# A change to a kernel

A Trainium2 kernel in raw Bass. Each change is traced through the code before it is run; then its result is given, and at the end why.

## The inputs

From the reference program:

~~~python
D_MODEL = 1024
BATCH = 1
SEQ = 512
DEPTH = 1
HEAD_DIM = 64
N_DIFF_HEADS = 4
DIFF_V_DIM = 2 * HEAD_DIM
N_SB_HEADS = 8
DIFF_QK_WIDTH = N_DIFF_HEADS * 2 * HEAD_DIM
DIFF_V_WIDTH = N_DIFF_HEADS * DIFF_V_DIM
SB_WIDTH = N_SB_HEADS * HEAD_DIM
MIX_WIDTH = DIFF_V_WIDTH + SB_WIDTH
QKV_WIDTH = 2 * DIFF_QK_WIDTH + DIFF_V_WIDTH + 3 * SB_WIDTH
QKV_SPLITS = (DIFF_QK_WIDTH, 2 * DIFF_QK_WIDTH, 2 * DIFF_QK_WIDTH + DIFF_V_WIDTH,
              2 * DIFF_QK_WIDTH + DIFF_V_WIDTH + SB_WIDTH,
              2 * DIFF_QK_WIDTH + DIFF_V_WIDTH + 2 * SB_WIDTH)
D_FF = 2816
CONV_WIDTH = 3
N_BUCKETS = 32
MAX_DISTANCE = 128
Q_BLOCK = 128
RMS_EPS = 1e-6
MIX_WIDTH_2 = D_MODEL
NSA_HEADS = MIX_WIDTH_2 // 2 // HEAD_DIM
NSA_KV_HEADS = 2
SWA_HEADS = MIX_WIDTH_2 // 2 // HEAD_DIM
SWA_KV_HEADS = 2
CMP_BLOCK = 32
CMP_STRIDE = 16
CMP_HIDDEN = 256
SEL_BLOCK = 64
SEL_TOPK = 16
SEL_Q_CHUNK = 64
NSA_WINDOW = 512
SWA_WINDOW = 128
BAND_BLOCK = 128
N_NSA_BRANCHES = 3
def setup_inputs(seed=0):
    out = dict(first_inputs(seed))
    for name, value in second_inputs(seed + 1).items():
        if name != "x":
            out[name + "_2"] = value
    return out
def setup_inputs(seed=0):
    import zlib
    import numpy as np
    out = dict(_drawn_inputs(seed))
    spreads = {}
    factors = {'lambda_q1': 3.721,
     'lambda_k1': 2.7,
     'lambda_q2': 64.0,
     'conv_b': 6.533,
     'cmp_k_pos_2': 27.021,
     'cmp_k_b1_2': 64.0,
     'cmp_v_b1_2': 21.551,
     'swa_sinks_2': 6.992}
    for name, (base, spread) in spreads.items():
        noise = np.random.default_rng([zlib.crc32(name.encode()), seed]).standard_normal(out[name].shape)
        drawn = base * np.exp(spread * noise) if base else spread * noise
        out[name] = jnp.asarray(drawn.astype(out[name].dtype))
    for name, factor in factors.items():
        out[name] = (out[name] * factor).astype(out[name].dtype)
    return out
~~~

## The kernel

This version passes the check below. Parts that the changes do not touch are left out, as marked.

~~~python
from contextlib import ExitStack
import math
import numpy as np
import concourse.bass as bass
from concourse import mybir
F32 = mybir.dt.float32
F32R = mybir.dt.float32r
I32 = mybir.dt.int32
ALU = mybir.AluOpType
ACT = mybir.ActivationFunctionType
AX_X = mybir.AxisListType.X
P = 128
T = 512
TB = T // P
D = 1024
KC = D // P
HD = 64
# ... lines 18 to 20 left out
RING = 6
AHEAD = RING - 1
DEEP = 4
# ... lines 24 to 30 left out
CMP_BLOCK, CMP_STRIDE, CMP_HID = 32, 16, 256
NCMP = (T - CMP_BLOCK) // CMP_STRIDE + 1
# ... lines 33 to 77 left out
    order += [U_MIX + (17 + CMP_AT[name] if name in CMP_AT else MIX_AT[name]) for name in FILL2_TASKS]
    return order + [U_WO2 + j for j in WO_ORDER] + list(range(U_UP3, N_UNITS))
MIX_AT = {n: i for i, n in enumerate(("q0", "q1", "q2", "q3", "ks", "kw", "kc", "vc",
                                      "qb0", "qb1", "qb2", "qb3", "kb"))}
CMP_AT = {f"{n}{t}": 4 * s + t for s, n in enumerate(("cmp_k", "cmp_v")) for t in range(4)}
MIX_FIRST = ["ks", "kw", "q0", "q1"]
FILL2_TASKS = (["kc", "vc", "q2"] + [f"cmp_k{t}" for t in range(4)] + ["q3"]
               + [f"cmp_v{t}" for t in range(4)] + ["kb", "qb0", "qb1", "qb2", "qb3"])
ORDER = unit_order()
def fill2_unit(name):
    return U_FILL2 + FILL2_TASKS.index(name)
def chunk_unit(ci):
    return (4 if ci < 4 else 8) + ci
CHUNK_BANK = [4, 5, 7, 6] + [7 - ci % 2 for ci in range(4, 16)]
EVAC2 = [n for n in MIX_FIRST + FILL2_TASKS if n in MIX_AT]
BANK2 = {"ks": 0, "kw": 1, "q0": 2, "q1": 3, "vc": 7}
NAT_BANK = [4, 5, 7, 2]
TURN_ORDER = [[c if kind == "diff" else 4 + c for kind, c in GROUPS1], [0, 1, 2, 3, 4, 6, 5, 7]]
FILL2 = [4] * 48 + [6] * 4 + [0] + [6] * 4 + [0] + [3] * 8 + [0] + [3] * 8 + [0] + [3] * 8
FILL2 = FILL2 + [(0, 4), 0] + [(0, 4), (3, 0)] * 5 + [(3, 12), (12, 6), 6]
def fill2_steps(name):
    return sum(12 if n in CMP_AT else 24 for n in FILL2_TASKS[:FILL2_TASKS.index(name) + 1])
def filled(table, count):
    total = 0
    for n, f in enumerate(table):
        total += sum(f) if isinstance(f, tuple) else f
        if total >= count:
            return n
    raise AssertionError(count)
FILL1 = ([7] * 8 + [8] * 4) * 2 + [7] * 8 + [6] * 4 + [5] * 4 + [4] * 3
FILL1 = FILL1 + [(0, 4)] * 2 + [(3, 4)] * 4 + [(3, 12), (12, 6)]
def turn_steps(g):
    return 4 * (g + 1) + 3 * max(0, g - 1)
NEXT_LATE = {14: 46, 15: 49}
def bucket_runs():
    exact = N_BUCKETS // 2
    runs = [(b, b, b) for b in range(exact)]
    d = np.arange(exact, T)
    large = exact + (np.log(d.astype(np.float32) / exact) / math.log(MAX_DISTANCE / exact)
                     * (N_BUCKETS - exact)).astype(np.int32)
    large = np.minimum(large, N_BUCKETS - 1)
    for b in range(exact, N_BUCKETS):
        at = d[large == b]
        if len(at):
            runs.append((b, int(at[0]), int(at[-1])))
    return runs
def build(nc, weights, x_t, params, rows, table_t, bias_line, out_t):
    with ExitStack() as top:
        def sem(name):
            return top.enter_context(nc.semaphore(name))
        def sb(name, shape, dtype=F32, ctx=top):
            return ctx.enter_context(nc.sbuf_tensor(name, shape, dtype))
        row = sb("row", [P, N_ROW])
        epsc = sb("epsc", [P, 1])
        rcol = sb("rcol", [P, TB])
        sb("gap0", [P, 8])
        w_hi = sb("w_hi", [P, RING, UNIT], F32R)
        with ExitStack() as scope:
            stage = sb("stage", [P, RING, UNIT], ctx=scope)
# ... lines 137 to 149 stand in the diff
        with ExitStack() as scope:
            Y2 = sb("Y2", [P, KC, T], ctx=scope)
        H_hi = sb("H_hi", [P, KC, T], F32R)
        H_lo = sb("H_lo", [P, KC, T], F32R)
        with ExitStack() as scope:
            A = sb("A", [P, FC, T], ctx=scope)
            A_hi = sb("A_hi", [P, DEEP, T], F32R, scope)
            A_lo = sb("A_lo", [P, DEEP, T], F32R, scope)
            conv = sb("conv", [P, 2, 2, T], ctx=scope)
        with ExitStack() as scope:
            with ExitStack() as inner:
                kp_hi_flat = sb("kp_hi", [P, 2 * T], F32R, inner)
                kp_lo_flat = sb("kp_lo", [P, 2 * T], F32R, inner)
            L1 = sb("L1", [P, 2, T], ctx=scope)
            scratch = sb("scratch", [P, 2 * T], ctx=scope)
            with ExitStack() as inner:
                C = sb("C", [P, 8, T], ctx=inner)
            with ExitStack() as inner:
                K_f = sb("K_f", [P, 2, T], ctx=inner)
                QF = sb("QF", [P, 6, T], ctx=inner)
                B_f = sb("B_f", [P, T], ctx=inner)
                QB = sb("QB", [P, 4, T], ctx=inner)
            with ExitStack() as inner:
                T_hi = sb("T_hi", [P, KC, T], F32R, inner)
            QK = sb("QK", [P, 16, T], ctx=scope)
            V = sb("V", [P, 2, TB, T], ctx=scope)
            O = sb("O", [P, TB, D], ctx=scope)
            with ExitStack() as inner:
                T_lo = sb("T_lo", [P, KC, T], F32R, inner)
            strip = sb("strip", [P, 8, T], ctx=scope)
            L0 = sb("L0", [P, 2, T], ctx=scope)
            ident_r = sb("ident_r", [P, P], F32R, scope)
            mask_r = sb("mask_r", [P, P], F32R, scope)
            cdist = sb("cdist", [P, P], ctx=scope)
            kc2 = sb("kc2", [P, 64], ctx=scope)
            hid = sb("hid", [P, 2, 2, 2 * NCMP], ctx=scope)
        W, WT = sq, tmp
        line = O[0:N_DIFF, 0, 0:LINE]
        kpair = V[:, 1, 0:2, :]
        def as_windows(t):
            return t[:, 0:16 * 2 * NCMP].rearrange("p (j n) -> p j n", j=16)
        kp_hi, kp_lo = as_windows(kp_hi_flat), as_windows(kp_lo_flat)
        kp = as_windows(scratch)
        def LM(m, n):
            return (L0, L1)[m][:, n % 2, :]
        def hidden(s):
            return QF[0:2 * NCMP, 0, s * CMP_HID:(s + 1) * CMP_HID]
        HOME2 = {"ks": K_f[:, 0, :], "kw": K_f[:, 1, :], "kb": B_f[:, :], "kc": QF[:, 0, :], "vc": QF[:, 1, :]}
        for r in range(4):
            HOME2[f"q{r}"], HOME2[f"qb{r}"] = QF[:, 2 + r, :], QB[:, r, :]
        vc4 = QF[:, 0, :]
        def cmp_L(g):
            return L1[:, g, :]
        def cmp_PT(h):
            return scratch[:, bass.ts(h, P)]
        def swa_strip(h):
            home = V[:, 1, h // 2, :]
            return home[:, (h % 2) * 256:(h % 2 + 1) * 256]
        PS = top.enter_context(nc.psum_tensor("PS", [P, 8, T], F32))
        def pc(name, k, n=1):
            a, _ = PARAMS[name]
            return par[:, a + k:a + k + n]
        loaded = [sem(f"loaded{i}") for i in range(RING)]
        hi_done = sem("hi_done")
        lo_done = sem("lo_done")
        unit_done = sem("unit_done")
        x_loaded = [sem(f"x_loaded{i}") for i in range(4)]
# ... lines 217 to 222 stand in the diff
        out_done = sem("out_done")
        block = top.enter_context(nc.Block())
        y_done = [sem(f"y_done{i}") for i in range(3)]
        unit_end = {}
        _ended = 0
        for _u in range(N_UNITS):
            _last = [(U_DN1, 0), (U_DN2, 1), (U_DN3, 2)]
            _of = [i for d, i in _last if d + FC - 2 <= _u < d + FC]
            if _of:
                unit_end[_u] = (y_done[_of[0]], KC)
            else:
                _ended += 1
                unit_end[_u] = (unit_done, _ended)
        def wait_unit(eng, u):
            done, count = unit_end[u]
            eng.wait_ge(done, count)
        norm_summed = sem("norm_summed")
        norm_log = sem("norm_log")
        norm_inverse = sem("norm_inverse")
        STAT = 6
        norms = []
        class Norm:
            def __init__(self, name, at, kind, src, before=None, stay=(), order=range(KC)):
                self.name, self.at, self.src, self.before, self.stay, self.order = name, at, src, before, stay, order
                self.total = rstd[:, :] if before is None else conv[:, 0, 0, :]
                if before is None and at > 1:
                    self.ready = sem(f"{name}_ready")
                self.fold = kind == "fold"
                self.adds = KC - 1 if self.fold else KC - 3 if kind == "final" else KC - 2
                self.banks = (2, 4) if kind == "final" else (STAT, 2)
                self.passed = 1 if self.fold else 2
                for other in norms:
                    self.passed += other.passes
# ... lines 256 to 261 stand in the diff
                    self.done = sem(f"{name}_done")
                else:
                    self.scaled = sem(f"{name}_scaled")
                if kind == "post":
                    self.x_done = sem(f"{name}_x_done")
            def wait_ready(self, eng, k):
                if self.at == 1:
                    eng.wait_ge(x_loaded[k // 2] if k else x0_loaded, 16)
                elif self.before is None:
                    eng.wait_ge(self.ready, k + 1)
                else:
                    eng.wait_ge(self.before.x_done, k + 1)
            def place(self, k):
                return PS[:, k, :] if k in self.stay else self.src[:, k, :]
        n_attn_pre = Norm("attn_pre", 1, "fold", X)
        n_attn_post = Norm("attn_post", 2, "post", QK, stay=(KC - 1,))
        n_ffn_pre = Norm("ffn_pre", 3, "fold", X, n_attn_post)
        n_ffn_post = Norm("ffn_post", 4, "post", Y2, stay=[k for k in range(KC) if k not in MOVED])
        n_ffn1 = Norm("ffn1", 5, "fold", X, n_ffn_post)
        n_mix = Norm("mix", 6, "fold", X)
        n_ffn2 = Norm("ffn2", 7, "fold", X, order=WO_ORDER)
        n_final = Norm("final", 8, "final", X)
        def halves():
            return [slice(0, T // 2), slice(T // 2, T)]
        def act_square(act, n, k, src):
            if k >= 2:
                act.wait_ge(n.added, max(1, k - 2))
            if n.fold or k < KC - 1:
                act.activation(sq[:, k % 2, :], src, ACT.Square).then_inc(n.squared, 1)
            else:
                for cols in halves():
                    act.activation(sq[:, k % 2, cols], src[:, cols], ACT.Square).then_inc(n.squared, 1)
        def dve_add(dve, n, k):
            dve.wait_ge(n.squared, k + 1)
            if k >= 2:
# ... lines 297 to 321 stand in the diff
                act.activation(rstd[:, cols], PS[:, n.banks[half], cols], ACT.Ln, bias=epsc[:, 0:1]).then_inc(norm_log, 1)
                act.wait_ge(norm_log, count)
                act.activation(rstd[:, cols], rstd[:, cols], ACT.Exp, scale=-0.5).then_inc(norm_inverse, 1)
        def act_fold(act, n, k):
            n.wait_ready(act, k)
            c = n.order[k]
            act.activation(H_hi[:, c, :], X[:, c, :], ACT.Copy, scale=pc(n.name, c)).then_inc(n.hi, 1)
        def act_norm(act, n):
            for k in range(KC):
                act_square(act, n, k, X[:, k, :])
            act_inverse(act, n)
        def dve_fold(dve, n, k):
            dve.wait_ge(n.hi, k + 1)
            c = n.order[k]
            dve.scalar_tensor_tensor(out=H_lo[:, c, :], in0=X[:, c, :], scalar=pc(n.name, c),
                                     in1=H_hi[:, c, :].bitcast(F32), op0=ALU.mult,
                                     op1=ALU.subtract).then_inc(n.done, 1)
# ... lines 339 to 344 stand in the diff
            for part in ([range(units - late), range(units - late, units)] if late else [range(units)]):
                pe.wait_ge(lo_done, u0 + part[-1] + 1)
                for k in range(KC):
                    pe.wait_ge(n.hi, k + 1)
                    c = n.order[k]
                    for j in part:
                        for w in (w_hi, w_lo):
                            pe.matmul(PS[:, j, :], w[:, (u0 + j) % RING, bass.ts(c, P)], H_hi[:, c, :],
                                      start=(k == 0 and w is w_hi), stop=False)
            for j in range(units):
                for k in range(KC):
                    if j == 0:
                        pe.wait_ge(n.done, k + 1)
                    c = n.order[k]
                    m = pe.matmul(PS[:, j, :], w_hi[:, (u0 + j) % RING, bass.ts(c, P)], H_lo[:, c, :],
                                  start=False, stop=(k == KC - 1))
                m.then_inc(unit_done, 1)
        def dve_post(dve, n):
            for half, cols in enumerate(halves()):
                dve.wait_ge(norm_inverse, n.passed - 1 + half)
                dve.scalar_tensor_tensor(out=tmp[:, 0, cols], in0=n.place(0)[:, cols], scalar=pc(n.name, 0),
                                         in1=rstd[:, cols], op0=ALU.mult, op1=ALU.mult).then_inc(n.scaled, 1)
                dve.wait_ge(n.scaled, half + 1)
                add = dve.tensor_tensor(X[:, 0, cols], X[:, 0, cols], tmp[:, 0, cols], ALU.add)
            add.then_inc(n.x_done, 1)
            for k in range(1, KC):
                if k >= 2:
                    dve.wait_ge(n.x_done, k - 1)
                dve.scalar_tensor_tensor(out=tmp[:, k % 2, :], in0=n.place(k), scalar=pc(n.name, k),
                                         in1=rstd[:, :], op0=ALU.mult, op1=ALU.mult).then_inc(n.scaled, 1)
                dve.wait_ge(n.scaled, k + 2)
                dve.tensor_tensor(X[:, k, :], X[:, k, :], tmp[:, k % 2, :], ALU.add).then_inc(n.x_done, 1)
        def split_matmul(pe, out, w_slot, w_cols, h_hi, h_lo, first, last, skip=False):
            a, b = w_hi[:, w_slot, w_cols], w_lo[:, w_slot, w_cols]
            pe.matmul(out, a, h_hi, start=first, stop=False, skip_group_check=skip)
            pe.matmul(out, a, h_lo, start=False, stop=False, skip_group_check=skip)
            return pe.matmul(out, b, h_hi, start=False, stop=last, skip_group_check=skip)
        def pe_chunk(pe, slot, bank, hi=H_hi, lo=H_lo):
            for k in range(KC):
                m = split_matmul(pe, PS[:, bank, :], slot, bass.ts(k, P), hi[:, k, :], lo[:, k, :],
                                 k == 0, k == KC - 1)
            m.then_inc(unit_done, 1)
        def pe_token_unit(pe, u, t, banks, width, free=None):
            for tb in range(TB):
                for kk in range(2):
                    k = 2 * t + kk
                    wh = w_hi[:, u % RING, kk * T:kk * T + width]
                    wl = w_lo[:, u % RING, kk * T:kk * T + width]
                    hh, hl = H_hi[:, k, bass.ts(tb, P)], H_lo[:, k, bass.ts(tb, P)]
                    o = PS[:, banks[tb], 0:width]
                    if free and kk == 0 and tb in free:
                        pe.wait_ge(*free[tb])
                    pe.matmul(o, hh, wh, start=(k == 0), stop=False)
                    pe.matmul(o, hh, wl, start=False, stop=False)
                    m = pe.matmul(o, hl, wh, start=False, stop=(k == KC - 1))
            m.then_inc(unit_done, 1)
        def act_hi(act, u):
            if u < N_UNITS:
                slot = u % RING
                act.wait_ge(loaded[slot], 16 * (u // RING + 1))
                act.activation(w_hi[:, slot, :], stage[:, slot, :], ACT.Copy).then_inc(hi_done, 1)
        def act_next(act, u):
            act_hi(act, u + AHEAD)
        def pool_lo(pool, u):
            slot = u % RING
            pool.wait_ge(hi_done, u + 1)
            for half in range(2):
                cols = bass.ts(half, T)
                lo = pool.tensor_tensor(w_lo[:, slot, cols], stage[:, slot, cols], w_hi[:, slot, cols].bitcast(F32),
                                        ALU.subtract)
# ... lines 415 to 425 left out
        def pe_ffn(pe, inst, u_up, u_dn, norm):
# ... lines 427 to 434 left out
            for f in range(FC - 2):
# ... lines 436 to 438 left out
                for at, m in enumerate(FIRST_ORDER if f == 0 else range(KC)):
                    if f == 0 and at in (2, 4, 6):
                        pe.wait_ge(zs, z0 + 2 * FC - 6 + at)
                    mm = split_matmul(pe, PS[:, m, :], slot, bass.ts(m, P), A_hi[:, f % DEEP, :], A_lo[:, f % DEEP, :],
                                      f == 0, False)
                mm.then_inc(unit_done, 1)
            pe.wait_ge(lo_done, u_dn + FC)
            for m in LAST_ORDER[inst]:
                for f in (FC - 2, FC - 1):
                    if m == LAST_ORDER[inst][0]:
                        pe.wait_ge(a_lo_done, inst * FC + f + 1)
                    mm = split_matmul(pe, PS[:, m, :], (u_dn + f) % RING, bass.ts(m, P), A_hi[:, f % DEEP, :],
                                      A_lo[:, f % DEEP, :], False, f == FC - 1)
                mm.then_inc(y_done[inst], 1)
        def act_ffn(act, inst, u_up, u_dn, convolved):
            g0 = inst * FC
            def split(f):
# ... lines 456 to 458 left out
                act.activation(A_hi[:, f % DEEP, :], A[:, f, :], ACT.Copy).then_inc(a_hi_done, 1)
# ... lines 460 to 492 left out
        def dve_strip(dve, h):
            dve.wait_ge(const_done, 16)
            dve.tensor_scalar(strip[:, h, :], L0[:, 1, :], slope(h), None, ALU.mult).then_inc(strips_done[1], 1)
        def dve_ffn(dve, inst, u_up, u_dn, convolved):
# ... lines 497 to 503 left out
            def split(f):
                dve.wait_ge(a_hi_done, g0 + f + 1)
                dve.tensor_tensor(A_lo[:, f % DEEP, :], A[:, f, :], A_hi[:, f % DEEP, :].bitcast(F32),
                                  ALU.subtract).then_inc(a_lo_done, 1)
            for n in range(FC):
# ... lines 509 to 518 left out
                for j in range(2):
                    dve.tensor_tensor(z[j], PS[:, pair_bank(n) + j, :], rstd[:, :], ALU.mult).then_inc(zs, 1)
# ... lines 521 to 605 left out
        for items in (items1, items2):
            pre, at = 0, 0
            for n, it in enumerate(items):
# ... lines 609 to 611 left out
                it.bank = [(it.map0 + m) % 3 for m in range(len(it.maps))]
# ... lines 613 to 632 left out
        T_PS, PV_PS = 3, 5
# ... lines 634 to 644 left out
        def dve_chunk(dve, ci):
# ... lines 646 to 648 left out
            dve.scalar_tensor_tensor(out=chunk1(ci), in0=PS[:, CHUNK_BANK[ci], :], scalar=1.0 if ci % 2 else SCALE,
                                     in1=rstd[:, :], op0=ALU.mult, op1=ALU.mult).then_inc(qk_evac[0], 1)
# ... lines 651 to 656 left out
        def dve_evac2(dve, name):
            u = fill2_unit(name) if name in FILL2_TASKS else U_MIX + MIX_FIRST.index(name)
            wait_unit(dve, u)
            dve.tensor_tensor(HOME2[name], PS[:, BANK2.get(name, 6), :], rstd[:, :], ALU.mult).then_inc(qk_evac[1], 1)
# ... lines 661 to 670 left out
        def pe_attn(pe, a, fill=None, per_item=()):
# ... lines 672 to 675 left out
            for n in range(len(items) + 3):
# ... lines 677 to 683 left out
                if it is not None and (it.kind == "diff" or n % 2 == 0):
# ... lines 685 to 688 left out
                    for cols in pieces(it.nk):
                        last = cols.stop == it.nk
                        for x, m in maps:
                            q, k = x.maps[m]
                            mm = pe.matmul(PS[:, x.bank[m], cols], q, k[:, cols], start=True,
                                           stop=(not last or x.kind != "sb"))
                            if last and (x.kind == "soft" or m == 1):
                                mm.then_inc(a.qk_done, 1)
                    if it.kind == "sb":
                        for x, m in maps:
                            pe.matmul(PS[:, x.bank[0], x.nk - P:x.nk], ident_r[:, :], mask_r[:, :],
                                      start=False, stop=True).then_inc(a.qk_done, 1)
                run_fill(early)
                if 2 <= n < len(items) + 2:
# ... lines 703 to 706 left out
                    for kb in range(it.nk // P):
                        mm = pe.transpose(PS[:, T_PS + it.n % 2, bass.ts(kb, P)], W[:, it.n % 2, bass.ts(kb, P)], ident[:, :])
                    mm.then_inc(a.turned, 1)
                run_fill(late)
                if n >= 3:
# ... lines 712 to 715 left out
                    for kb in range(it.nk // P):
                        mm = pe.matmul(PS[:, PV_PS, 0:it.dv], WT[:, it.n % 2, bass.ts(kb, P)], it.v[kb],
                                       start=(kb == 0), stop=(kb == it.nk // P - 1))
                    mm.then_inc(a.pv_done, 1)
                for what in a.hooks["pe"].get(n, []):
                    what(pe)
        def act_attn(act, a, link, after):
            items = a.items
            for n in range(len(items) + 2):
                for what in a.hooks["act0"].get(n, []):
                    what(act)
                if n < len(items) and items[n].kind == "sb":
# ... lines 728 to 734 left out
                    c = link(act.activation(z, PS[:, it.bank[0], 0:it.nk], ACT.Abs))
# ... lines 736 to 757 left out
                if n >= 2:
# ... lines 759 to 762 left out
                    act.activation(WT[:, it.n % 2, 0:it.nk], PS[:, T_PS + it.n % 2, 0:it.nk], ACT.Copy).then_inc(a.wt_ready, 1)
                for what in a.hooks["act"].get(n, []):
                    what(act)
        def dve_attn(dve, a, link, after):
            items = a.items
            for n in range(len(items) + 4):
# ... lines 769 to 782 left out
                if n < len(items):
# ... lines 784 to 790 left out
                    S = PS[:, it.bank[0], 0:it.nk]
                    if it.kind == "sb":
# ... lines 793 to 798 left out
                        dve.tensor_tensor(z, S, z, ALU.subtract).then_inc(a.s_read, 1)
                    else:
                        for m in range(len(it.maps)):
                            dve.tensor_tensor_reduce(
                                out=LM(m, n)[:, 0:it.nk], in0=PS[:, it.bank[m], 0:it.nk], in1=it.bias,
# ... lines 804 to 836 left out
        def pe_turn1(pe, b, g):
            k, bank = TURN_ORDER[b][g], 7
# ... lines 839 to 848 left out
            for i in range(TB):
                mm = pe.transpose(PS[:, bank, bass.ts(i, P)], O[:, i, bass.ts(k, P)], ident[:, :])
                if i == TB - 1:
                    mm.then_inc(o_turned[b], 1)
# ... lines 853 to 856 left out
        def act_turn1(act, b, g):
            act.wait_ge(o_turned[b], g + 1)
            act.activation(turned(b, g)[0], PS[:, 7, :], ACT.Copy).then_inc(o_hi[b], 1)
        def dve_turn1(dve, b, g):
            hi, lo = turned(b, g)
            dve.wait_ge(o_hi[b], g + 1)
            dve.tensor_tensor(lo, PS[:, 7, :], hi.bitcast(F32), ALU.subtract).then_inc(o_split[b], 1)
        def pe_wo1(pe, b, at, groups):
            u, j = (U_WO, U_WO2)[b] + at, WO_ORDER[at]
            for g in groups:
                hi, lo = turned(b, g)
                pe.wait_ge(o_split[b], g + 1)
                cols = bass.ts(TURN_ORDER[b][g], P)
                for x, (w, h) in enumerate(((w_hi, hi), (w_hi, lo), (w_lo, hi))):
                    mm = pe.matmul(PS[:, j, :], w[:, u % RING, cols], h, start=(g == 0 and x == 0),
                                   stop=(g == 7 and x == 2))
                    if g == 7 and x == 2:
                        mm.then_inc(unit_done, 1)
                    yield
        def pe_chunk_steps(pe, u, bank):
            pe.wait_ge(lo_done, u + 1)
            for k in range(KC):
                for x, (w, h) in enumerate(((w_hi, H_hi), (w_hi, H_lo), (w_lo, H_hi))):
                    mm = pe.matmul(PS[:, bank, :], w[:, u % RING, bass.ts(k, P)], h[:, k, :],
                                   start=(k == 0 and x == 0), stop=(k == KC - 1 and x == 2))
                    if k == KC - 1 and x == 2:
                        mm.then_inc(unit_done, 1)
# ... lines 884 to 902 left out
        def pe_mlp(pe, name):
# ... lines 904 to 913 left out
            for j4 in range(4):
                j, cols = 4 * t + j4, slice(j4 * CMP_HID, (j4 + 1) * CMP_HID)
                pe.matmul(o, kp_hi[:, j, :], w_hi[:, u % RING, cols], start=(j == 0), stop=False)
                yield
                pe.matmul(o, kp_hi[:, j, :], w_lo[:, u % RING, cols], start=False, stop=False)
                yield
                mm = pe.matmul(o, kp_lo[:, j, :], w_hi[:, u % RING, cols], start=False, stop=(j == 15))
                if j4 == 3:
                    mm.then_inc(unit_done, 1)
# ... lines 923 to 961 left out
        def head_group(p):
            heads = 1 if GROUPS1[p][0] == "diff" else 2
            k = TURN_ORDER[0][p]
            cols = O[:, :, bass.ts(k, P)]
            done = groups1[p + 1] if p < 7 else len(items1)
            return cols, heads, done
        def pool_head_square(p):
            def what(pool):
                cols, _, done = head_group(p)
                pool.wait_ge(at1.o_done, done)
                z = scratch[:, 0:T].rearrange("p (i d) -> p i d", i=TB)
                pool.tensor_tensor(z, cols, cols, ALU.mult).then_inc(head_sq, 1)
            return what
        def pool_head_scale(p):
            def what(pool):
                cols, heads, _ = head_group(p)
                pool.wait_ge(head_root, p + 1)
                if heads == 1:
                    x = cols
# ... lines 981 to 987 left out
                else:
                    x = cols.rearrange("p i (h d) -> p i h d", h=2)
# ... lines 990 to 1031 left out
        def pe_rcol(pe, n):
            pe.wait_ge(norm_inverse, n.passed)
            for tb in range(TB):
                mm = pe.transpose(PS[:, STAT, bass.ts(tb, P)], rstd[:, bass.ts(tb, P)], ident[:, :])
            mm.then_inc(rcol_turned, 1)
        def dve_rcol(dve, b):
            dve.wait_ge(rcol_turned, b + 1)
            dve.tensor_copy(rcol[:, :], PS[:, STAT, :].rearrange("p (b c) -> p b c", b=TB)[:, :, 0]).then_inc(rcol_done, 1)
# ... lines 1040 to 1059 left out
        def act_windows(s):
            def what(act):
                act.wait_ge(cm["kp"], s + 1)
                act.activation(kp_hi, kp, ACT.Copy).then_inc(cm["kp_hi"], 1)
            return what
        def pool_windows_lo(s):
            def what(pool):
                pool.wait_ge(cm["kp_hi"], s + 1)
                pool.tensor_tensor(kp_lo, kp, kp_hi.bitcast(F32), ALU.subtract).then_inc(cm["kp_lo"], 1)
            return what
        def act_hidden(s):
            def what(act):
                act.wait_ge(cm["raw"], 64)
                wait_unit(act, fill2_unit(("cmp_k3", "cmp_v3")[s]))
                act.activation(hidden(s), PS[0:2 * NCMP, 7, 0:CMP_HID], ACT.Copy).then_inc(cm["mlp"], 1)
            return what
        def pe_hidden(pe):
            pe.wait_ge(cm["mlp"], 2)
            for s in range(2):
                for half in range(2):
                    at = s * CMP_HID + half * P
                    mm = pe.transpose(PS[:, 7, at:at + 2 * NCMP], hidden(s)[:, bass.ts(half, P)],
                                      ident[0:2 * NCMP, 0:2 * NCMP])
            mm.then_inc(cm["pre_t"], 1)
# ... lines 1084 to 1091 left out
        def pe_second(pe):
# ... lines 1093 to 1097 left out
            for i in range(4):
                for g in range(2):
                    for half in range(2):
                        mm = pe.matmul(PS[32 * i:32 * i + NCMP, 7, g * HD:(g + 1) * HD],
                                       hid[:, 1, half, g * NCMP:(g + 1) * NCMP], pc("w2_v", half * HD, HD),
                                       start=(half == 0), stop=(half == 1))
            mm.then_inc(cm["kv"], 1)
# ... lines 1105 to 1108 left out
        def act_second(act):
            act.wait_ge(cm["kv"], 1)
            act.wait_ge(cm["none"], 2)
            for g in range(2):
                rows = slice(g * HD, (g + 1) * HD)
                act.activation(kc2[rows, g * 32:g * 32 + NCMP], PS[rows, 7, P:P + NCMP], ACT.Copy).then_inc(cm["kv_sb"], 1)
            for i in range(4):
                rows = slice(32 * i, 32 * i + NCMP)
                act.activation(vc4.rearrange("p (g i d) -> p g i d", g=2, i=TB)[rows, :, i, :],
                               PS[rows, 7, 0:2 * HD].rearrange("p (g d) -> p g d", g=2), ACT.Copy).then_inc(cm["kv_sb"], 1)
        def pe_cmp_s(half):
            def what(pe):
# ... lines 1121 to 1123 left out
                for r in (2 * half, 2 * half + 1):
                    for i in range(TB):
                        mm = pe.matmul(PS[:, 7, bass.ts(4 * (r % 2) + i, 64)], QF[:, 2 + r, bass.ts(i, P)], kc2[:, :],
                                       start=True, stop=True)
                mm.then_inc(cm["s"], 1)
# ... lines 1129 to 1148 left out
        def dve_cmp_shift(g):
            def what(dve):
# ... lines 1151 to 1158 left out
                dve.tensor_tensor(cmp_logits(g), cmp_logits(g), mx.unsqueeze(2).to_broadcast([P, 16, NCMP]),
                                  ALU.subtract).then_inc(cm["l"], 1)
# ... lines 1161 to 1189 left out
        def pe_cmp_turn(g):
            def what(pe):
# ... lines 1192 to 1195 left out
                for r in range(4):
                    mm = pe.transpose(PS[:, 7, bass.ts(r, P)], cmp_L(g)[:, bass.ts(r, P)], ident[:, :])
                mm.then_inc(cm["t"], 1)
            return what
        def act_cmp_turn(g):
            def what(act):
                act.wait_ge(cm["t"], g + 1)
                act.activation(scratch[:, bass.ts(g, T)], PS[:, 7, :], ACT.Copy).then_inc(cm["pt"], 1)
            return what
        def pe_cmp_pv(pair):
            def what(pe):
# ... lines 1207 to 1209 left out
                for h in (2 * pair, 2 * pair + 1):
                    mm = pe.matmul(PS[:, 7, bass.ts(h % 2, 256)], cmp_PT(h), vc4[:, bass.ts(h // 4, 256)], start=True, stop=True)
                mm.then_inc(cm["pv"], 1)
# ... lines 1213 to 1235 left out
        hook(at2, "act", at + 1, act_gelu)
        hook(at2, "dve0", at + 2, dve_blank_values)
        hook(at2, "pe", at + 3, pe_second)
        hook(at2, "act", at + 4, act_second)
        for half in range(2):
            hook(at2, "dve", at + 3 + half, dve_cmp_blank(half))
            hook(at2, "pe", at + 5 + 3 * half, pe_cmp_s(half))
            hook(at2, "dve", at + 6 + 3 * half, dve_cmp_logits(half))
        for g in range(2):
            hook(at2, "dve", at + 10 + 2 * g, dve_cmp_shift(g))
            hook(at2, "act", at + 11 + 2 * g, act_cmp_exp(g))
            hook(at2, "dve", at + 14 + 2 * g, dve_cmp_probs(g))
            hook(at2, "dve", at + 15 + 2 * g, dve_cmp_weigh(g))
            hook(at2, "pe", at + 17 + 2 * g, pe_cmp_turn(g))
            hook(at2, "act", at + 18 + 2 * g, act_cmp_turn(g))
        for pair in range(4):
            hook(at2, "pe", at + 21 + 2 * pair, pe_cmp_pv(pair))
            hook(at2, "dve", at + 22 + 2 * pair, dve_cmp_add(pair))
        for g in range(6):
            at = filled(FILL2, fill2_steps("qb3") + turn_steps(g)) + 1
            hook(at2, "act0", at, lambda act, g=g: act_turn1(act, 1, g))
            hook(at2, "dve0", at, lambda dve, g=g: dve_turn1(dve, 1, g))
        @block.sync
        def _(sp):
            def load(u0, u1):
                for u in range(u0, u1):
                    if u >= RING:
                        wait_unit(sp, u - RING)
                    sp.dma_start(stage[:, u % RING, :], weights[ORDER[u]]).then_inc(loaded[u % RING], 16)
            first = weights[ORDER[0]]
            sp.dma_start(stage[:, 0, 0:T], first[:, 0:T]).then_inc(w0_loaded, 16)
            sp.dma_start(stage[:, 0, T:UNIT], first[:, T:UNIT]).then_inc(loaded[0], 16)
            sp.dma_start(X[:, 1, :], x_t[:, 1, :]).then_inc(x_loaded[0], 16)
            load(1, 2)
            for pair in range(1, 4):
                sp.dma_start(X[:, 2 * pair:2 * pair + 2, :], x_t[:, 2 * pair:2 * pair + 2, :]).then_inc(x_loaded[pair], 16)
                if pair < 3:
                    load(pair + 1, pair + 2)
            sp.dma_start(par[:, KC:], params[:, KC:]).then_inc(par_loaded, 16)
            sp.dma_start(tab[:, :], table_t).then_inc(tab_loaded, 16)
            sp.dma_start(row[:, :], rows.to_broadcast([P, N_ROW])).then_inc(row_loaded, 16)
            load(4, fill2_unit("kc") + RING)
            sp.wait_ge(qk_evac[1], EVAC2.index("kc") + 1)
            for s in range(2):
                if s == 1:
                    load(fill2_unit("kc") + RING, fill2_unit("vc") + RING + 1)
                    sp.wait_ge(cm["kp"], 1)
                    sp.wait_ge(qk_evac[1], EVAC2.index("vc") + 1)
                for g in range(2):
                    src = QF[g * HD:(g + 1) * HD, s, :]
                    sp.dma_start(kpair[0:HD, g, :], src).then_inc(cm["raw"], 16)
                    sp.dma_start(kpair[HD:P, g, 0:T - 1], src[:, 1:T]).then_inc(cm["raw"], 16)
            load(fill2_unit("vc") + RING + 1, N_UNITS)
            for k in range(KC):
                sp.wait_ge(n_final.scaled, k + 1)
                sp.dma_start(out_t[:, k, :], Y2[:, k, :]).then_inc(out_done, 16)
            sp.wait_ge(out_done, 16 * KC)
        @block.gpsimd
        def _(pool):
# ... lines 1295 to 1301 stand in the diff
            pool.wait_ge(const_done, 4)
            pool.affine_select(out=ident[:, :], in_=ident[:, :], compare_op=ALU.not_equal, fill=1.0, base=0,
                               pattern=[[-1, P]], channel_multiplier=1).then_inc(const_done, 1)
            pool.affine_select(out=strip[:, N_DIFF, 0:P], in_=strip[:, N_DIFF, 0:P], compare_op=ALU.is_gt, fill=MASKED,
                               base=0, pattern=[[-1, P]], channel_multiplier=1).then_inc(const_done, 1)
            pool.wait_ge(const_done, 6)
            pool.tensor_copy(ident_r[:, :], ident[:, :]).then_inc(const_done, 1)
            pool.tensor_copy(mask_r[:, :], strip[:, N_DIFF, 0:P]).then_inc(const_done, 1)
            pool.wait_ge(w0_hi, 1)
            pool.tensor_tensor(w_lo[:, 0, 0:T], stage[:, 0, 0:T], w_hi[:, 0, 0:T].bitcast(F32),
                               ALU.subtract).then_inc(w0_lo, 1)
            pool.wait_ge(hi_done, 1)
            pool.tensor_tensor(w_lo[:, 0, T:UNIT], stage[:, 0, T:UNIT], w_hi[:, 0, T:UNIT].bitcast(F32),
                               ALU.subtract).then_inc(lo_done, 1)
            run(1, 2)
            for u in range(2, 5):
                pool.wait_ge(n_attn_pre.done, 2 * u)
                run(u, u + 1)
            run(5, chunk_unit(4) + AHEAD)
            pool_attn(pool, at1)
            run(U_WO + AHEAD, U_UP2 + 12)
            pool.wait_ge(n_ffn1.done, KC)
            di, ci = L0[:, 0, :].bitcast(I32), tmp[:, 0, 0:P].bitcast(I32)
            dist, cd = L0[:, 1, :], cdist[:, :]
            pool.iota(di, pattern=[[-1, T]], base=3 * P, channel_multiplier=1).then_inc(const_done, 1)
            pool.iota(ci.rearrange("p (i c) -> p i c", i=4),
                      pattern=[[P, 4], [-CMP_STRIDE, 32]], base=-(CMP_BLOCK - 1), channel_multiplier=1).then_inc(const_done, 1)
            pool.wait_ge(const_done, 10)
            pool.tensor_copy(dist, di).then_inc(const_done, 1)
            pool.tensor_copy(cd, ci).then_inc(const_done, 1)
            pool.wait_ge(const_done, 12)
            pool.affine_select(out=WT[:, 1, 0:256], in_=dist[:, 256:512], compare_op=ALU.is_ge, fill=FAR,
                               base=P, pattern=[[-1, 256]], channel_multiplier=1).then_inc(const_done, 1)
            pool.wait_ge(const_done, 13)
            pool.affine_select(out=WT[:, 1, 0:256], in_=WT[:, 1, 0:256], compare_op=ALU.is_gt, fill=FAR,
                               base=0, pattern=[[1, 256]], channel_multiplier=-1).then_inc(const_done, 1)
            pool.affine_select(out=dist, in_=dist, compare_op=ALU.is_ge, fill=FAR,
                               base=3 * P, pattern=[[-1, T]], channel_multiplier=1).then_inc(const_done, 1)
            pool.affine_select(out=cd.rearrange("p (i c) -> p i c", i=4),
                               in_=cd.rearrange("p (i c) -> p i c", i=4), compare_op=ALU.is_ge, fill=FAR,
                               base=-(CMP_BLOCK - 1), pattern=[[P, 4], [-CMP_STRIDE, 32]], channel_multiplier=1).then_inc(const_done, 1)
            run(U_UP2 + 12, U_NAT + 3 + AHEAD)
            pool_attn(pool, at2)
            run(U_WO2 + AHEAD, N_UNITS)
        @block.scalar
        def _(act):
            count = [0]
            def link(ins):
                ins.then_inc(act_self, 1)
                count[0] += 1
                return count[0]
            def after(c):
                act.wait_ge(act_self, c)
            act.dma_start(X[:, 0, :], x_t[:, 0, :]).then_inc(x0_loaded, 16)
            act.dma_start(par[:, 0:KC], params[:, 0:KC]).then_inc(gain_loaded, 16)
            act.wait_ge(w0_loaded, 16)
            act.activation(w_hi[:, 0, 0:T], stage[:, 0, 0:T], ACT.Copy).then_inc(w0_hi, 1)
            act.wait_ge(gain_loaded, 16)
            act_fold(act, n_attn_pre, 0)
            act.wait_ge(loaded[0], 16)
            act.activation(w_hi[:, 0, T:UNIT], stage[:, 0, T:UNIT], ACT.Copy).then_inc(hi_done, 1)
            act_fold(act, n_attn_pre, 1)
# ... lines 1364 to 1380 left out
            for ci in range(4):
# ... lines 1382 to 1385 left out
                if ci == 1:
                    act.wait_ge(rcol_done, 1)
                    for tb in range(TB):
                        act.activation(V[:, 1, tb, :], PS[:, tb, :], ACT.Copy,
# ... lines 1390 to 1405 left out
            for at, j in enumerate(WO_ORDER):
                wait_unit(act, U_WO + at)
                act_square(act, n_attn_post, at, PS[:, j, :])
                if at < KC - 1:
                    act.activation(QK[:, j, :], PS[:, j, :], ACT.Copy).then_inc(n_attn_post.ready, 1)
# ... lines 1411 to 1420 left out
            for k, m in enumerate(LAST_ORDER[0]):
                act.wait_ge(y_done[0], k + 1)
                act_square(act, n_ffn_post, k, PS[:, m, :])
                if m in MOVED:
                    act.activation(Y2[:, m, :], PS[:, m, :], ACT.Copy).then_inc(y_moved, 1)
# ... lines 1426 to 1448 left out
            for tb in (3, 0, 1, 2):
                act.activation(V[:, 0, tb, 0:NAT2], PS[:, NAT_BANK[tb], 0:NAT2], ACT.Copy,
# ... lines 1451 to 1471 left out
        def _(pe):
            pe.wait_ge(const_done, 1)
# ... lines 1474 to 1503 left out
            pe.wait_ge(const_done, 8)
# ... lines 1505 to 1543 left out
        def _(dve):
# ... lines 1545 to 1581 left out
            after(link(dve.tensor_tensor(small[:, 0:1], small[:, 5:6], small[:, 4:5], ALU.subtract)))
            after(link(dve.tensor_scalar(small[:, 0:1], small[:, 0:1], LAM_INIT, None, ALU.subtract)))
            dve.wait_ge(const_done, 8)
# ... lines 1585 to 1588 left out
            for k in range(1, n_attn_post.adds + 1):
# ... lines 1590 to 1595 left out
            for k in range(1, n_ffn_post.adds + 1):
# ... lines 1597 to 1633 left out
            for k in range(KC):
                residual(2, n_final, k)
                if 2 <= k <= n_final.adds + 1:
                    dve_add(dve, n_final, k - 1)
            for half, cols in enumerate(halves()):
                dve.wait_ge(norm_inverse, n_final.passed - 1 + half)
                first = dve.scalar_tensor_tensor(out=Y2[:, 0, cols], in0=X[:, 0, cols], scalar=pc("final", 0),
                                                 in1=rstd[:, cols], op0=ALU.mult, op1=ALU.mult)
            first.then_inc(n_final.scaled, 1)
            for k in range(1, KC):
                dve.scalar_tensor_tensor(out=Y2[:, k, :], in0=X[:, k, :], scalar=pc("final", k),
                                         in1=rstd[:, :], op0=ALU.mult, op1=ALU.mult).then_inc(n_final.scaled, 1)
def kernel(**inp):
# ... lines 1647 to 1652 left out
    def by_token(w):
        wide = np.zeros((D, T), f32)
        wide[:, :w.shape[1]] = w
        return wide.reshape(4, 2, P, T).transpose(0, 2, 1, 3).reshape(4, P, UNIT)
    def up(w):
        w = w.reshape(D, 2, FC, P).transpose(0, 2, 1, 3).reshape(D, 2 * FF)
        return chunks(w)
    def pairs(w):
        return w.reshape(D, 2, 4, HD).transpose(0, 2, 1, 3).reshape(D, 8 * HD)
# ... lines 1662 to 1665 left out
    qk = np.stack([a.reshape(D, 4, P) for a in (dq, dk, sq_, sk)], axis=2).reshape(D, 16 * P)
# ... lines 1667 to 1681 left out
    def cols(v):
        return np.asarray(v).reshape(-1, P).T
    params = np.concatenate(
        [cols(inp[n]) for n in ("attn_pre_norm", "attn_post_norm", "ffn_pre_norm", "ffn_post_norm",
# ... lines 1686 to 1704 left out
    return np.ascontiguousarray(out.transpose(2, 1, 0).reshape(1, T, D))
~~~

## The check

Each version is built for the chip and then run in the instruction-level simulator with its race detector on. The run must end, and the outputs must be finite and agree with the reference within bounds. A version can fail by a data race, a semaphore race, a deadlock, NaN or inf, wrong values, a read of memory that it has not written, or a refusal by the build. The simulator fills memory that was never written with NaN and refuses most reads of bytes that still belong to an earlier tile.

## Change 1, to the kernel above

~~~diff
--- before.py
+++ after.py
@@ -137,13 +137,15 @@
         w_lo = sb("w_lo", [P, RING, UNIT], F32R)
         X = sb("X", [P, KC, T])
         par = sb("par", [P, N_PARAMS])
-        ones = sb("ones", [P, P])
+        ones = sb("ones", [P, P], F32R)
         ident = sb("ident", [P, P])
         stat = sb("stat", [P, 4, 8])
         small = sb("small", [P, 64])
         tab = sb("tab", [N_DIFF, N_BUCKETS])
         gates = sb("gates", [P, TB, 3 * N_NSA])
         sb("gap1", [P, 8])
+        with ExitStack() as scope:
+            sq_parts = sb("sq_parts", [P, 2, T], F32R, scope)
         sq = sb("sq", [P, 2, T])
         rstd = sb("rstd", [P, T])
         tmp = sb("tmp", [P, 2, T])
@@ -217,6 +219,7 @@
         x0_loaded, w0_loaded, w0_hi, w0_lo, gain_loaded = map(sem, ("x0_loaded", "w0_loaded", "w0_hi", "w0_lo", "gain_loaded"))
         par_loaded, row_loaded, tab_loaded = map(sem, ("par_loaded", "row_loaded", "tab_loaded"))
         const_done = sem("const_done")
+        ones_filled = sem("ones_filled")
         dve_self = sem("dve_self")
         act_self = sem("act_self")
         line_out = sem("line_out")
@@ -256,6 +259,7 @@
                 self.passes = 1 if self.fold else 2
                 norms.append(self)
                 self.squared = sem(f"{name}_squared")
+                self.total_hi, self.total_lo = sem(f"{name}_total_hi"), sem(f"{name}_total_lo")
                 self.added = sem(f"{name}_added")
                 if kind == "fold":
                     self.hi = sem(f"{name}_hi")
@@ -297,25 +301,38 @@
                 dve.wait_ge(n.added, k - 1)
             dve.tensor_tensor(n.total, sq[:, 0, :] if k == 1 else n.total, sq[:, k % 2, :],
                               ALU.add).then_inc(n.added, 1)
+        def total_part(part):
+            return sq_parts[:, part, :]
+        def act_total(act, n):
+            act.wait_ge(n.added, n.adds)
+            act.activation(total_part(0), n.total, ACT.Copy).then_inc(n.total_hi, 1)
+        def dve_total(dve, n):
+            dve.wait_ge(n.total_hi, 1)
+            dve.tensor_tensor(total_part(1), n.total, total_part(0).bitcast(F32), ALU.subtract).then_inc(n.total_lo, 1)
         def pe_stat(pe, n):
+            if n.fold:
+                pe.wait_ge(n.total_lo, 1)
+                for part in range(2):
+                    mm = pe.matmul(PS[:, STAT, :], ones[:, :], total_part(part), start=(part == 0), stop=(part == 1))
+                mm.then_inc(norm_summed, 1)
+                return
             pe.wait_ge(n.added, n.adds)
-            if n.fold:
-                pe.matmul(PS[:, STAT, :], ones[:, :], n.total, start=True, stop=True).then_inc(norm_summed, 1)
-                return
             for bank, cols in zip(n.banks, halves()):
-                pe.matmul(PS[:, bank, cols], ones[:, :], n.total[:, cols], start=True, stop=False)
+                pe.matmul(PS[:, bank, cols], ones[:, :].bitcast(F32), n.total[:, cols], start=True, stop=False)
             for k in range(n.adds + 1, KC - 1):
                 pe.wait_ge(n.squared, k + 1)
                 for bank, cols in zip(n.banks, halves()):
-                    pe.matmul(PS[:, bank, cols], ones[:, :], sq[:, k % 2, cols], start=False, stop=False)
+                    pe.matmul(PS[:, bank, cols], ones[:, :].bitcast(F32), sq[:, k % 2, cols], start=False, stop=False)
             for half, (bank, cols) in enumerate(zip(n.banks, halves())):
                 pe.wait_ge(n.squared, KC + half)
-                pe.matmul(PS[:, bank, cols], ones[:, :], sq[:, (KC - 1) % 2, cols], start=False,
+                pe.matmul(PS[:, bank, cols], ones[:, :].bitcast(F32), sq[:, (KC - 1) % 2, cols], start=False,
                           stop=True).then_inc(norm_summed, 1)
         def pe_warm(pe, count):
             for _ in range(count):
-                pe.matmul(PS[:, 0, 0:P], ones[:, :], ones[:, :], start=True, stop=True)
+                pe.matmul(PS[:, 0, 0:P], ones[:, :].bitcast(F32), ones[:, :].bitcast(F32), start=True, stop=True)
         def act_inverse(act, n):
+            if n.fold:
+                act_total(act, n)
             for half, cols in enumerate([slice(0, T)] if n.fold else halves()):
                 count = n.passed - n.passes + half + 1
                 act.wait_ge(norm_summed, count)
@@ -339,6 +356,7 @@
         def dve_norm(dve, n, wait=True):
             for k in range(1, n.adds + 1):
                 dve_add(dve, n, k)
+            dve_total(dve, n)
             if wait:
                 dve.wait_ge(norm_inverse, n.passed)
         def pe_first(pe, n, u0, units, late=0):
@@ -1295,7 +1313,9 @@
             def run(u0, u1):
                 for u in range(u0, u1):
                     pool_lo(pool, u)
-            pool.memset(ones[:, :], 1.0 / D).then_inc(const_done, 1)
+            pool.memset(rstd[:, 0:P], 1.0 / D).then_inc(ones_filled, 1)
+            pool.wait_ge(ones_filled, 1)
+            pool.tensor_copy(ones[:, :], rstd[:, 0:P]).then_inc(const_done, 1)
             pool.memset(ident[:, :], 0.0).then_inc(const_done, 1)
             pool.memset(epsc[:, :], EPS).then_inc(const_done, 1)
             pool.memset(strip[:, N_DIFF, 0:P], 0.0).then_inc(const_done, 1)
~~~

### Trace

1. The diff in order.
   - `ones` becomes F32R, still 512 B per partition.
   - `sq_parts` [P,2,T] F32R is opened in a scope that closes just before `sq` is allocated.
   - New semaphores are `ones_filled`, and `total_hi` and `total_lo` for each norm.
   - `act_total` and `dve_total` write parts 0 and 1.
   - `pe_stat` for a fold norm runs two F32R matmuls into bank 6. The other norms and `pe_warm` bitcast `ones` to F32.
   - `act_inverse` calls `act_total` for folds, and `dve_norm` calls `dve_total`.
   - Pool fills `rstd[:, 0:P]` with 1/1024, waits `ones_filled`, and copies it into `ones`.

2. Where does `sq_parts` lie? It takes 2·512·4 = 4096 B and is released at the `with` exit, and `sq` takes 4096 B from the same point. Part 0 is therefore `sq[:,0,:]` and part 1 is `sq[:,1,:]`. The layout does not grow.

3. Does part 0 overwrite a square still in use? For a fold, `self.adds` is 7. Add k=1 reads slots 0 and 1, k=2 reads slot 0, k=4 reads slot 0, and the last, k=7, reads slot 1. `act_total` waits `n.added` ≥ 7, so every square has been consumed. `dve.wait_ge(n.total_hi, 1)` comes before part 1 is written, after the same seven adds. That overlap closes.

4. Does the next user of `sq` overwrite a part while PE reads it? PE increments `norm_summed` on the part-1 matmul. Matmuls complete in program order, so part 0 has been read too. ACT waits `norm_summed` inside `act_inverse` before it can issue a later norm's square. The same wait protects `rstd`: PE waited `total_lo`, so DVE's read of `n.total` precedes the Ln that overwrites it.

5. Arithmetic and legality of the fold sum. ACT writes F32R part 0. DVE subtracts its F32 bitcast from the total and writes F32R part 1. Both matmul operands are F32R, and the output is 512 fp32 columns, exactly one bank. The flags run start=True, stop=False, then start=False, stop=True, so the first clears the bits and the second adds. The value 1/1024 is a power of two, so rounding `ones` costs nothing. The split recovers most of the total's precision. No value error appears here.

6. The semaphore cycle for a fold is: DVE add 7, ACT `total_hi`=1, DVE `total_lo`=1, PE `norm_summed`, ACT inverse. No arrow points back. A post or final norm passed through `dve_norm` would wait for a `total_hi` that nobody raises, but the printed loops over `n_attn_post.adds` and `n_ffn_post.adds` and the final loop call adds themselves. The calls for the five fold norms are left out. Whether each goes through `dve_norm` cannot be read from the print, so no deadlock is claimed.

7. `const_done` count. Before the change, the memsets of `ones`, `ident`, `epsc` and `strip` gave 4. Now the copy replaces the first, and the total at `pool.wait_ge(const_done, 4)` is unchanged. The two selects give 6 and the two F32R copies give 8, as before. The memset increments `ones_filled` instead, and `pool.wait_ge(ones_filled, 1)` orders memset and copy. The read of filled bytes is covered.

8. Who else touches `rstd[:, 0:P]` early? `n_attn_pre = Norm("attn_pre", 1, "fold", X)` has `before=None`, so `self.total = rstd[:, :]`. Its first `dve_add` runs with k=1: `dve.wait_ge(n.squared, 2)`, then `dve.tensor_tensor(n.total, sq[:, 0, :], sq[:, 1, :], ...)`. This writes all 512 columns of `rstd`, the 128 scratch columns among them. Is this write held behind Pool's memset and copy?

9. Following the wait backwards: `n.squared` is raised by ACT's Square of `X[:, 0, :]` and `X[:, 1, :]`. The printed ACT prefix waits `w0_loaded`, `gain_loaded`, `loaded[0]` and, through `wait_ready`, `x0_loaded` and `x_loaded[0]`. All of these are DMA completions. `w0_hi` and `hi_done` go from ACT to Pool, the wrong direction. `act_square` with k<2 waits for nothing.

10. Could a Pool signal reach ACT or DVE indirectly? Weight loads for units 0 to 5 need no `wait_unit`, so `act_hi` on them has no Pool ancestor. Unit 6 would bring PE, and with it `lo_done`, into the chain, but the first norm's squares need no unit at all. Pool waits on `n_attn_pre.done` at `2 * u`, again DVE to Pool. PE's `pe.wait_ge(const_done, 1)` orders the copy before PE's matmuls, and PE reports back through `norm_summed`, which comes after the seven adds. ACT lines 1364 to 1380 and DVE lines 1545 to 1581 are left out. The visible DVE wait, `dve.wait_ge(const_done, 8)`, stands after the lambda arithmetic.

11. Before the change this missing edge was harmless: Pool wrote `ones`, which neither ACT nor DVE touches, and `rstd` had no Pool access. The borrowed scratch creates a write-write pair (memset against add 1) and a read-write pair (copy against add 1). Engines have separate instruction streams and meet only at semaphores. Pool will usually be done long before X arrives, but elapsed time is not an order. `ones_filled` is waited on by Pool alone and gives DVE nothing.

12. Remaining places. The `ones` F32 bitcasts in the half-width statistics and `pe_warm` pair F32 with F32. Pool touches only SBUF. The warm matmul still follows `const_done` ≥ 1, raised by the copy, first in Pool's order. Nothing else new stands out.

13. Weighing: the alias of `sq_parts` on `sq` is closed by `n.added` ≥ 7 and `norm_summed`. The fill through `rstd` has no printed edge to DVE's first accumulation into those bytes. A wait in the omitted prologues could supply one; otherwise the race detector should report `rstd`, early in the run and before any value is judged. The forecast is a data race, held with moderate confidence.

Verdict before the run: it fails with a data race (chance of passing: 36 in 100).

### Result

The version failed with a data race.

~~~text
RaceCondition: Single-core race (core 0)
WRITE(rstd) without proper synchronization with prior op READ(rstd) which is Pool instruction #6, but this WRITE is only synchronized with Pool instructions through #4.
Prior Instruction I-612 :  PL TensorCopy wait:S[ones_filled]>=1 out=[dt.float32r@ones_set:[[128, 128], [1, 128]]] in=[dt.float32@rstd_set:[[512, 128], [1, 128]]]  update:S[const_done]++1
Current Instruction I-12756 : DVE TensorTensor wait:S[attn_pre_squared]>=2 out=[dt.float32@rstd_set:[[512, 128], [1, 512]]] in=[dt.float32@sq_set:[[1024, 128], [1, 512]], dt.float32@sq_set+512:[[1024, 128], [1, 512]]] op=AluOpType.add  update:S[attn_pre_added]++1
~~~

## Trying a fix

Steps 8 to 11 found it: Pool #6 (I-612) is the copy reading `rstd`, and I-12756 is DVE's add 1, synchronized with Pool only through #4. The fill needs scratch private to Pool; `ident`, also [P,P] F32, serves if its zeroing waits for the copy.

~~~diff
--- before.py
+++ after.py
@@ -1314,7 +1314,8 @@
                 for u in range(u0, u1):
                     pool_lo(pool, u)
-            pool.memset(rstd[:, 0:P], 1.0 / D).then_inc(ones_filled, 1)
+            pool.memset(ident[:, :], 1.0 / D).then_inc(ones_filled, 1)
             pool.wait_ge(ones_filled, 1)
-            pool.tensor_copy(ones[:, :], rstd[:, 0:P]).then_inc(const_done, 1)
+            pool.tensor_copy(ones[:, :], ident[:, :]).then_inc(const_done, 1)
+            pool.wait_ge(const_done, 1)
             pool.memset(ident[:, :], 0.0).then_inc(const_done, 1)
             pool.memset(epsc[:, :], EPS).then_inc(const_done, 1)
~~~

Pool no longer touches `rstd`, so add 1 has no partner there. `ident` is filled, copied and zeroed under `ones_filled` and then `const_done` 1, and the count of 4 before the selects is unchanged. The new wait is met by Pool's own copy, so it cannot block. The remaining risk is a left-out fold that bypasses `dve_norm` and never raises `total_lo`, or a left-out early user of `ident`. Passing is likely. Chance of passing: 85 in 100.

The patched version passed the check.

The run confirms that with Pool off `rstd` the race is gone and that no left-out user of `ident` or fold outside `dve_norm` breaks the check; the patched version was not run on a chip. The patch cures the fault and keeps the whole change. The memsets of `epsc` and `strip` now also wait for the copy to complete, though only the zeroing of `ident` needs that wait. The try says that the fill "needs scratch private to Pool", which is too strict: `ident` is read by PE later, so it is Pool's alone only during this setup, and a wait in DVE for the copy before add 1 would also have ordered the pair in the message.

## Why change 1 failed

The deciding rule is in the Trainium skill's architecture overview: engines run in parallel, and unsynchronised access to the same memory is a real hazard. Before the change, Pool filled `ones` directly and had no access to `rstd`, so these lines needed no edge to DVE. A chip could put partial sums into `ones` if DVE came first. The input DMAs make that order unlikely, and it was not run.

The trace in hindsight. The forecast was right, and by the right cause. Steps 8 and 9 decided it: the add writes "all 512 columns of `rstd`", and its semaphore has no printed Pool ancestor.

One slip is in step 4: "DVE's read of `n.total` precedes the Ln that overwrites it". That holds where the total is `rstd`. For `n_ffn_pre` and `n_ffn1` it is `conv[:, 0, 0, :]`, which the Ln does not write.

Steps 9 and 10 leaned on left-out ACT and DVE prologues. The result settles that these supply no edge covering the copy. Step 11's write-write pair with the memset is not named by the message. The patched version has no such pair, since its memset fills `ident`. Step 3's alias and step 6's doubt about `dve_norm` calls raised no complaint in the patched version.

To carry over. When a setup step borrows an existing buffer as scratch on another engine, find each other engine's first access to that buffer that could conflict with the scratch use, and follow its waits back to the scratch's last access. A semaphore waited on only by the borrowing engine does not cover it.
